# A change to a kernel

A Trainium2 kernel in raw Bass. Each change is traced through the code before it is run; then its result is given, and at the end why.

## The inputs

From the reference program:

~~~python
D_MODEL = 2048
BATCH = 1
SEQ = 256
DEPTH = 1
CHUNK = 64
PLE_DIM = 256
DN_HEADS = 16
DN_HEAD_DIM = 128
DN_WIDTH = DN_HEADS * DN_HEAD_DIM
SHORT_CONV = 4
CONV_CH = D_MODEL
CONV_KERNEL = 31
N_BRANCHES = 2
EPS = 1e-6
IN_SIZES = (3 * DN_WIDTH,
            DN_WIDTH,
            DN_HEADS,
            DN_HEADS,
            2 * CONV_CH,
            CONV_CH,
            N_BRANCHES * D_MODEL)
IN_COLS = sum(IN_SIZES)
DEPTH_2 = 2
N_MEM = 256
N_A_LAYERS = DEPTH_2 // 2
N_B_LAYERS = DEPTH_2 - N_A_LAYERS
HEAD_DIM = 128
MIX_WIDTH = D_MODEL
MEM_HEADS = 4
MEM_WIDTH = MEM_HEADS * HEAD_DIM
BRANCH_WIDTH = MIX_WIDTH - MEM_WIDTH
POOL_WINDOWS = (2, 4, 8, 16)
N_POOL_GROUPS = len(POOL_WINDOWS)
POOL_GROUP = BRANCH_WIDTH // N_POOL_GROUPS
MOBA_HEADS = BRANCH_WIDTH // HEAD_DIM
MOBA_BLOCK = 256
MOBA_TOPK = 3
Q_CHUNK = 64
IN_WIDTH = 2 * BRANCH_WIDTH + 2 * MEM_WIDTH
DEEPNORM_ALPHA = (2 * DEPTH_2) ** 0.25
DEEPNORM_BETA = (8 * DEPTH_2) ** -0.25
LN_EPS = 1e-5
def setup_inputs(seed=0):
    out = dict(first_inputs(seed))
    for name, value in second_inputs(seed + 1).items():
        if name != "x":
            out[name + "_2"] = value
    return out
def setup_inputs(seed=0):
    import zlib
    import numpy as np
    out = dict(_drawn_inputs(seed))
    spreads = {}
    factors = {'b_gate': 8.0,
     'b_dw': 3.751,
     'ln_g': 2.9,
     'ln_b': 8.0,
     'pool_scale_2': 23.804,
     'g_dn_out': 2.844,
     'mem_2': 3.883,
     'w_mem_kv_2': 3.765}
    for name, (base, spread) in spreads.items():
        noise = np.random.default_rng([zlib.crc32(name.encode()), seed]).standard_normal(out[name].shape)
        drawn = base * np.exp(spread * noise) if base else spread * noise
        out[name] = __import__('jax').numpy.asarray(drawn.astype(out[name].dtype))
    for name, factor in factors.items():
        out[name] = (out[name] * factor).astype(out[name].dtype)
    return out
~~~

## The kernel

This version passes the check below. Parts that the changes do not touch are left out, as marked.

~~~python
from contextlib import ExitStack
import numpy as np
import concourse.bass as bass
from concourse import mybir
F32 = mybir.dt.float32
F32R = mybir.dt.float32r
ALU = mybir.AluOpType
ACT = mybir.ActivationFunctionType
AX = mybir.AxisListType
P = 128
D = 2048
S = 256
TT = S // P
KC = D // P
NB = 512
UNITS = 4
UK = KC // UNITS
# ... lines 18 to 23 left out
PG = 384
# ... lines 25 to 27 left out
COL_A, COL_BA, COL_B = 0, 4 * D, 4 * D + 2 * HEADS
COL_GATE_B = COL_B + 4 * D
# ... lines 30 to 36 left out
BLK_PLE = BLK_MEM_V0 + 1
BLK_MEM1 = BLK_PLE + 4
# ... lines 39 to 73 left out
def program(nc, t, out, ctx):
# ... lines 75 to 82 left out
    gate_a_dram = nc.dram_tensor("gate_a_tanh", (S, D), F32, kind="Internal").ap()
    gate_b_dram = nc.dram_tensor("gate_b_tanh", (S, D), F32, kind="Internal").ap()
# ... lines 85 to 90 left out
    spot = [17 * kib]
    def sb(name, shape, dt=F32):
        h = nc.alloc_sbuf_tensor_at(name, shape, dt, offset=spot[0])
        spot[0] += (4 * int(np.prod(shape[1:])) + 31) // 32 * 32
        assert spot[0] <= nc.sbuf_usable_end
        return h
# ... lines 97 to 100 left out
    raw = sb("raw", [P, UNITS, UK, NB])
    w_hi = sb("w_hi", [P, 2, UK, NB], F32R)
    w_lo = sb("w_lo", [P, 2, UK, NB], F32R)
    in_hi = sb("in_hi", [P, KC, S], F32R)
    in_lo = sb("in_lo", [P, KC, S], F32R)
    at_a = spot[0]
    oa_hi = sb("oa_hi", [P, KC, S], F32R)
    oa_lo = sb("oa_lo", [P, KC, S], F32R)
    at_b = spot[0]
# ... lines 110 to 119 stand in the diff
    ln_eps = sb("ln_eps", [P, 1])
    halfpow = sb("halfpow", [P, 8])
    pool_eps = sb("pool_eps", [P, 4])
    at_g = spot[0]
    spot[0] = at_a
    x_cols = sb("x_cols", [P, KC, S])
    x_sq = sb("x_sq", [P, KC, S])
    assert spot[0] <= at_b
    spot[0] = at_b
# ... lines 129 to 136 left out
    spot[0] = at_b
    gc_b = sb("gc_b", [P, TT * HEADS, P])
    proj = sb("proj", [P, TT, NB])
# ... lines 140 to 143 left out
    spot[0] = at_g
# ... lines 145 to 156 left out
    assert spot[0] <= nc.sbuf_usable_end
    spot[0] = at_a
    sv_u = sb("sv_u", [P, SUB, SUB])
    bproj = sb("bproj", [P, TT, NB])
# ... lines 161 to 165 left out
    assert spot[0] <= at_a + 16 * kib
    spot[0] = at_a + 16 * kib
# ... lines 168 to 173 left out
    assert spot[0] <= at_a + 28 * kib
    spot[0] = at_a + 28 * kib
    kq4 = sb("kq4", [P, GROUP, 2, P])
    assert spot[0] <= at_b
    spot[0] = at_b
# ... lines 179 to 183 left out
    assert spot[0] <= at_b + 32 * kib
    spot[0] = at_g
    gst = sb("gst", [P, 2, TT, NB])
    zs4 = sb("zs4", [P, GROUP, TT, P])
    o_t = sb("o_t", [P, TT, GROUP, P])
    spot[0] = at_b
    zb = sb("zb", [P, KC, S])
    ub = sb("ub", [P, KC, S])
    spot[0] = at_a
    mem_hi = sb("mem_hi", [P, KC, S], F32R)
# ... lines 194 to 200 stand in the diff
    kT1 = sb("kT1", [P, MOBA_HEADS, S])
    v1_ = sb("v1_", [P, TT, 3 * NB])
    mqT1 = sb("mqT1", [P, MEM_HEADS, S])
# ... lines 204 to 212 stand in the diff
    spot[0] = at_g
    mkT = sb("mkT", [P, 2, MEM_HEADS, S])
    mv = sb("mv", [P, 2, TT, NB])
    spot[0] = at_g
    ln_b0a = sb("ln_b0a", [P, D // 2])
    spot[0] = at_g + 8 * kib
    ln_b0b = sb("ln_b0b", [P, D // 2])
    spot[0] = at_g + 16 * kib
    at_v = spot[0]
    vec = sb("vec", [P, D])
    spot[0] = at_v
    gat_a = sb("gat_a", [P, 2, TT, NB])
    spot[0] = at_v
    mem_cols = sb("mem_cols", [P, 2, 4, S])
    spot[0] = at_v
    bands = sb("bands", [P, TT, len(POOL_WINDOWS), S])
    at_s = spot[0]
# ... lines 230 to 235 stand in the diff
    sqb = sb("sqb", [P, 2, 4, S])
    mub = sb("mub", [P, S])
    rsb = sb("rsb", [P, S])
    spot[0] = at_s
    gat_b = sb("gat_b", [P, 2, TT, NB])
    spot[0] = at_s
# ... lines 242 to 246 left out
    zneg = sb("zneg", [P, GROUP, P])
    oss = sb("oss", [P, TT * GROUP])
    orn = sb("orn", [P, TT * GROUP])
    usum = sb("usum", [P, S])
# ... lines 251 to 271 stand in the diff
    ones = const[:, K_ONE:K_ONE + P]
    level5 = const[:, K_LVL5:K_LVL5 + P]
    def both(x):
        return x.unsqueeze(1).broadcast_to([P, TT, P])
    sem = nc.alloc_semaphore
# ... lines 277 to 281 left out
    names = ("chan_in", "gain_in", "x_in0", "x_in1", "cols_hi", "cols_lo", "x_summed", "ba_in", "consts_in", "x_ss", "x_rms",
# ... lines 283 to 294 left out
    for n in ("gb_tanh", "mean_ready", "centred", "squared", "sq_summed", "var_done",
              "rstd_ready", "ln_scaled", "ln_affine", "ln_tanh", "ln_silu", "ln_gated", "ub_hi_done", "ub_lo_done",
              "gat_loaded0", "gat_loaded1", "mix_ready", "mem_loaded0", "mem_loaded1", "mem_saved", "mem_back", "vec_loaded", "heads_done",
              "heads_taken", "mo_summed", "mo_scaled", "ms_ready", "ms_rms", "x_added",
              "wpp_loaded", "e_done", "pr_ready",
              "pool_done", "pool_ready", "pw_loaded0", "pw_loaded1", "pw_ready",
# ... lines 301 to 306 left out
    def reach(eng, which, value):
        if not isinstance(value, int) or value > 0:
            eng.wait_ge(which, value)
# ... lines 310 to 312 left out
    def load_heads(sp, blk, base, h, behind={}):
        for u in range(UNITS):
            reach(sp, lo_ready[u], UK * blk)
            for g in range(4):
                sp.dma_start(raw[:, u, :, g * P:(g + 1) * P],
                             w_in[:, u * UK:(u + 1) * UK, bass.ds(base + g * D + h * P, P)]).then_inc(w_loaded[u], 16)
            for transfers in behind.get(u, ()):
                transfers(sp)
    def load_block(sp, blk, w, col):
        for u in range(UNITS):
            load_unit(sp, blk, u, w[:, u * UK:(u + 1) * UK, bass.ds(col, NB)])
# ... lines 324 to 332 left out
    def hi_piece(act, blk, q):
# ... lines 334 to 344 left out
        act.activation(piece(blk, q)[0], raw[:, u, q % UK], ACT.Copy).then_inc(hi_ready[u], 1)
    def lo_piece(dve, blk, q):
# ... lines 347 to 349 left out
        dve.tensor_tensor(lo, raw[:, u, q % UK], hi.bitcast(F32), ALU.subtract).then_inc(lo_ready[u], 1)
# ... lines 351 to 354 left out
    def pe_block(pe, blk, parity, hi, lo, between=None):
        for q in range(KC):
# ... lines 357 to 360 left out
            for tile in range(TT):
                o = pairs[parity][:, tile]
                xh, xl = hi[:, q, tile * P:(tile + 1) * P], lo[:, q, tile * P:(tile + 1) * P]
                wh, wl = w_hi[:, u % 2, q % UK], w_lo[:, u % 2, q % UK]
                pe.matmul(o, xh, wh, start=(q == 0), stop=False)
                pe.matmul(o, xh, wl, start=False, stop=False)
                mm = pe.matmul(o, xl, wh, start=False, stop=(q == KC - 1))
# ... lines 368 to 373 left out
    def pe_last_block(pe, blk, parity, hi, lo):
        reach(pe, psum_free, blk - 1)
        for tile in range(TT):
            o = pairs[parity][:, tile]
            for q in range(KC):
                if tile == 0:
                    pe.wait_ge(lo_ready[q // UK], UK * blk + q % UK + 1)
                xh, xl = hi[:, q, tile * P:(tile + 1) * P], lo[:, q, tile * P:(tile + 1) * P]
                wh, wl = piece(blk, q)
                pe.matmul(o, xh, wh, start=(q == 0), stop=False)
                pe.matmul(o, xh, wl, start=False, stop=False)
                mm = pe.matmul(o, xl, wh, start=False, stop=(q == KC - 1))
            mm.then_inc(psum_ready, 1)
    def act_block(act, blk, between=None):
# ... lines 388 to 395 left out
    def dve_block(dve, blk, between=None, pieces_after=EVENLY):
        for hs in range(2 * KC):
# ... lines 398 to 403 left out
    def keys_pe(pe, h, hs):
# ... lines 405 to 412 left out
        if hs == 19:
# ... lines 414 to 419 left out
            for tile in range(TT):
                own = slice(tile * P, (tile + 1) * P)
                mm = pe.matmul(RA[:, tile * S:(tile + 1) * S], conv[:, 1, own], conv[:, 0:2, own], start=True, stop=True)
            mm.then_inc(s["kk_done"], 1)
    def keys_act(act, h, par, hs):
        if hs == 0:
# ... lines 426 to 428 left out
            act.activation(proj[:, 0], pairs[par][:, 0], ACT.Copy, scale=x_rms[:, 0:1])
            act.activation(proj[:, 1], pairs[par][:, 1], ACT.Copy, scale=x_rms[:, 1:2]).then_inc(psum_free, 1)
# ... lines 431 to 433 left out
        if hs == 5:
# ... lines 435 to 438 left out
            for c in range(3):
                ins = act.activation(conv[:, c], conv_in[:, c, 0:S], ACT.Copy, scale=cw[:, 0, c:c + 1])
# ... lines 441 to 444 left out
        if hs == 20:
# ... lines 446 to 450 left out
            act.activation(tok[:, 0].rearrange("p c n -> p (c n)"), QA[:, 0:3 * P], ACT.Copy)
            act.activation(tok[:, 1].rearrange("p c n -> p (c n)"), QB[:, 0:3 * P], ACT.Copy)\
# ... lines 453 to 492 left out
        if hs in (7, 10, 13):
# ... lines 494 to 518 left out
    def scores_dve(dve, h, par, hs):
# ... lines 520 to 528 left out
        if hs == 3:
# ... lines 530 to 533 left out
            for tile in range(TT):
                ins = dve.tensor_scalar(dexp[:, tile], gc_b[:, bass.ds(tile * HEADS + h, 1)].rearrange("p a n -> p (a n)"),
                                        hst[:, par, 4 + tile:5 + tile], 0.0, ALU.subtract, ALU.min)
# ... lines 537 to 540 left out
        if hs == 11:
            dve.wait_ge(s["kk_done"], h + 1)
            dve.wait_ge(s["decay_ready"], h + 1)
            for tile in range(TT):
                ins = dve.scalar_tensor_tensor(ap[:, par, tile], RA[:, tile * S:(tile + 1) * S].rearrange("p (c n) -> p c n", c=2),
# ... lines 546 to 561 left out
    def solve_stage_act(act):
        act.wait_ge(s["sv_loaded"], 16 * 8)
        act.wait_ge(s["ap_ready"], HEADS)
        act.activation(RA[:, :], sv_u[:, 0:16].rearrange("p r i -> p (r i)"), ACT.Copy)
        act.activation(RB[:, 0:15 * 16].rearrange("p (r i) -> p r i", r=15), sv_u[:, 16:31, 16:32], ACT.Copy)\
           .then_inc(s["sv_copied"], 1)
    def solve_dve(dve, n):
        j, last = divmod(n, 2)
        rows, after = j + 1, SUB - 1 - j
        part = RB[:, S:S + rows * after].rearrange("p (r i) -> p r i", r=rows)
# ... lines 572 to 576 left out
        if not last:
            u = RA[:, SUB * j + j + 1:SUB * (j + 1)] if j < 16 else RB[:, 16 * (j - 16) + j - 15:16 * (j - 15)]
            ins = dve.tensor_tensor(part, sv_w[:, 0:rows, j:j + 1].broadcast_to([P, rows, after]),
                                    u.unsqueeze(1).broadcast_to([P, rows, after]), ALU.mult)
        else:
            w = sv_w[:, 0:rows, j + 1:SUB]
            ins = dve.tensor_tensor(w, w, part, ALU.subtract)
        ins.then_inc(s["sv_step"], 1)
    def solve_turn_act(act):
        act.wait_ge(s["sv_step"], SOLVE_STEPS)
        act.activation(sv_u[:, :, :], sv_w[:, :, :].rearrange("p r i -> p i r"), ACT.Copy).then_inc(s["sv_copied"], 1)
# ... lines 588 to 594 left out
        to = (tt4, t4)[k]
# ... lines 596 to 619 left out
        for which, names in (("rule_on_pe", ON_PE), ("rule_on_act", ON_ACT), ("rule_on_dve", ON_DVE)):
            if name in names:
                return s[which], len(names) * g + names.index(name) + 1
    def rule_pe(pe, g, hs):
        at_of = lambda h, tile: ap4[:, g % 2, h, tile, 1]
        qk_of = lambda h, tile: ap4[:, g % 2, h, tile, 0]
        if hs == 2:
# ... lines 627 to 629 left out
            for tile in range(TT):
                for h in range(GROUP):
                    mm = pe.matmul(four_of((RA, RB)[tile])[:, h], at_of(h, tile), t4[:, tile, h], start=True, stop=True)
                mm.then_inc(s["rule_on_pe"], 1)
        if hs == 5:
            reach(pe, s["tt_zeroed"], 2 * g)
            for tile in range(TT):
                pe.wait_ge(*step(f"x_ready{tile}", g))
                for h in range(GROUP):
                    mm = pe.matmul(four_of((RA, RB)[tile])[:, h], x5[:, tile, h], tt4[:, tile, h], start=True, stop=True)
                mm.then_inc(s["rule_on_pe"], 1)
        for tile, at in ((0, 7), (1, 17)):
            if hs == at:
# ... lines 643 to 647 left out
                for h in range(GROUP):
                    mm = pe.matmul(four_of(RA)[:, h], tt4[:, tile, h], vbk4[:, h, 0] if tile == 0 else r1[:, h],
                                   start=(h == 0), stop=True, skip_group_check=True)
                mm.then_inc(s["rule_on_pe"], 1)
            if hs == at + 2:
# ... lines 653 to 655 left out
                for h in range(GROUP):
                    mm = pe.matmul(four_of(RB)[:, h], at_of(h, tile), y2z[:, h], start=True, stop=True)
                mm.then_inc(s["rule_on_pe"], 1)
            if hs == at + 4:
                pe.wait_ge(*step(f"z_ready{tile}", g))
                for h in range(GROUP):
                    mm = pe.matmul(four_of(RA)[:, h], tt4[:, tile, h], zneg[:, h], start=False, stop=True, skip_group_check=True)
# ... lines 663 to 697 left out
    def rule_act(act, g, hs):
        for tile, at in ((0, 8), (1, 18)):
            if hs == at:
                act.wait_ge(*step(f"y_done{tile}", g))
                reach(act, *step(*(("z_done0", g) if tile else ("z_done1", g - 1))))
                act.activation(y2z[0:64].rearrange("p h n -> p (h n)"), RA[0:64, :], ACT.Copy).then_inc(s["rule_on_act"], 1)
            if hs == at + 2:
                act.wait_ge(*step(f"z_done{tile}", g))
                reach(act, *step(*(("v_done0", g) if tile else ("v_done1", g - 1))))
                act.activation(zneg[64:P].rearrange("p h n -> p (h n)"), RB[64:P, :], ACT.Copy, scale=-1.0).then_inc(s["rule_on_act"], 1)
        if hs == 14:
            act.wait_ge(*step("s1_done", g))
            reach(act, *step("qs1_done", g - 1))
            act.activation(s1[:, :, :].rearrange("p h n -> p (h n)"), RB[:, :], ACT.Copy).then_inc(s["rule_on_act"], 1)
# ... lines 712 to 721 left out
    def oa_act(act, g, hs):
        if hs == 10:
            if g == 1:
                act.wait_ge(s["ubz_stored"], 16 * KC)
            for c in range(2):
                act.wait_ge(s["og_cols"], 2 * g + c + 1)
                at = GROUP * g + 2 * c
                act.activation(oa_hi[:, at:at + 2].rearrange("p k n -> p (k n)"), (QA, QB)[c][:, :], ACT.Copy).then_inc(s["oa_hi_done"], 1)
# ... lines 730 to 745 left out
    def rule_dve(dve, g, hs):
        if hs == 3:
            reach(dve, *step("o_summed", g - 1))
            for tile in range(TT):
                dve.wait_ge(*step(f"x_done{tile}", g))
                dve.tensor_tensor(x5[:, tile], four_of((RA, RB)[tile]), each(level5), ALU.mult).then_inc(s["rule_on_dve"], 1)
        if hs == 6:
            reach(dve, s["tt_zeroed"], 2 * g)
            for tile in range(TT):
                dve.wait_ge(*step(f"d_done{tile}", g))
                dve.tensor_tensor(tt4[:, tile], four_of((RA, RB)[tile]), tt4[:, tile], ALU.add).then_inc(s["rule_on_dve"], 1)
        for tile, at in ((0, 12), (1, 22)):
            if hs == at:
# ... lines 759 to 763 left out
                dve.tensor_copy(vn[:, :, :], four_of(RA)).then_inc(s["rule_on_dve"], 1)
# ... lines 765 to 768 left out
        if hs == 16:
            dve.wait_ge(*step("ks1_done", g))
            for h in range(GROUP):
                ins = dve.scalar_tensor_tensor(r1[:, h], four_of(RA)[:, h], head_all[:, GROUP * g + h, 9:10], vbk4[:, h, 1],
                                               ALU.mult, ALU.add)
            ins.then_inc(s["rule_on_dve"], 1)
        if hs == 24:
            dve.wait_ge(*step("o_done1", g))
            dve.wait_ge(*step("oq_ready", g))
            dve.tensor_tensor(o_t[:, 1], four_of(RB), oq[:, :, :], ALU.add).then_inc(s["rule_on_dve"], 1)
# ... lines 779 to 792 left out
    def oa_dve(dve, g, hs):
        if hs == 11:
            if g == 1:
                dve.wait_ge(s["gate_a_stored"], 16 * KC)
            for c in range(2):
                dve.wait_ge(s["oa_hi_done"], 2 * g + c + 1)
                at = GROUP * g + 2 * c
                dve.tensor_tensor(oa_lo[:, at:at + 2].rearrange("p k n -> p (k n)"), (QA, QB)[c][:, :],
                                  oa_hi[:, at:at + 2].rearrange("p k n -> p (k n)").bitcast(F32), ALU.subtract)\
# ... lines 802 to 821 left out
    def group_act(act, j, par, hs):
        if hs == 0:
            act.wait_ge(psum_ready, BLK_B + j + 1)
            reach(act, s["glu_ready"], j)
            act.activation(bproj[:, 0], pairs[par][:, 0], ACT.Copy, scale=x_rms[:, 0:1])
            act.activation(bproj[:, 1], pairs[par][:, 1], ACT.Copy, scale=x_rms[:, 1:2]).then_inc(psum_free, 1)
        if hs == 3:
            act.wait_ge(s["gate_biased"], j + 1)
            reach(act, s["gate_a_stored"], 16 * j)
            act.activation(bth[:, :, :, :].rearrange("p t c n -> p t (c n)"), bproj[:, :, P:NB], ACT.Tanh, scale=0.5)\
               .then_inc(s["b_tanh"], 1)
        if hs == 10:
            act.wait_ge(s["b_cols"], j + 1)
            reach(act, s["u_ready"], j - 1)
            act.activation(upad[:, par, LONG - 1:LONG - 1 + S], QA[:, 0:S], ACT.Copy, scale=0.5)
            reach(act, s["ubz_stored"], 16 * (j - 1))
            act.activation(ubz[:, par, 0], QA[:, S:2 * S], ACT.Copy, scale=0.25)\
               .then_inc(s["b_cols_taken"], 1)
        if hs in ACT_TAP_AT:
# ... lines 841 to 846 left out
            act.activation(tap[:, n % 2], upad[:, par, k:k + S], ACT.Copy, scale=cwl[:, k:k + 1])\
# ... lines 848 to 871 left out
    def group_dve(dve, j, par, hs):
        if hs == 0:
            dve.wait_ge(psum_free, BLK_B + j + 1)
            dve.wait_ge(s["bg_loaded"], 16 * j + 16)
            dve.tensor_tensor(bproj[:, :, 3 * P:NB], bproj[:, :, 3 * P:NB], both(bg[:, :]), ALU.add)\
# ... lines 877 to 917 left out
    def b_buffers_pool(pool):
        pool.wait_ge(s["cols_lo"], KC // 2)
# ... lines 920 to 924 left out
    def rule_buffers_pool(pool):
# ... lines 926 to 933 left out
        pool.dma_start(vec[:, :], t["b_gate"][0, D:2 * D].partition_broadcast(P)).then_inc(s["vec_loaded"], 16)
    BANKS = (QA, QB, RA, RB)
# ... lines 936 to 944 left out
    def turn_act(act, base, hi, factor=1.0, groups=range(KC // 2)):
        for g in groups:
            act.wait_ge(s["turned"], base + g + 1)
            act.activation(hi[:, 2 * g:2 * g + 2].rearrange("p k n -> p (k n)"), BANKS[(base + g) % 4][:, :], ACT.Copy, scale=factor)\
               .then_inc(s["turned_hi"], 1)
    def turn_dve(dve, base, hi, lo, factor=1.0, groups=range(KC // 2)):
        for g in groups:
            dve.wait_ge(s["turned_hi"], base + g + 1)
            dve.scalar_tensor_tensor(lo[:, 2 * g:2 * g + 2].rearrange("p k n -> p (k n)"), BANKS[(base + g) % 4][:, :], factor,
                                     hi[:, 2 * g:2 * g + 2].rearrange("p k n -> p (k n)").bitcast(F32),
                                     ALU.mult, ALU.subtract).then_inc(s["turned_lo"], 1)
    def split_x_act(act, groups):
        for g in groups:
            act.wait_ge(s[f"x_in{g // 4}"], 16)
            for k in (2 * g, 2 * g + 1):
                ins = act.activation(in_hi[:, k], x_cols[:, k], ACT.Copy, scale=chan[:, CH_GPRE + k:CH_GPRE + k + 1])
            ins.then_inc(s["cols_hi"], 1)
    def split_x_dve(dve, groups):
        for g in groups:
            dve.wait_ge(s["cols_hi"], g + 1)
            for k in (2 * g, 2 * g + 1):
                ins = dve.scalar_tensor_tensor(in_lo[:, k], x_cols[:, k], chan[:, CH_GPRE + k:CH_GPRE + k + 1], in_hi[:, k].bitcast(F32),
                                               ALU.mult, ALU.subtract)
            ins.then_inc(s["cols_lo"], 1)
# ... lines 969 to 977 left out
    def columns_loads_pool(pool):
        pool.wait_ge(s["cols_hi"], 2)
        pool.dma_start(const[:, :], t["shape_constants"]).then_inc(s["consts_in"], 16)
        pool.wait_ge(s["cols_hi"], KC // 2)
# ... lines 982 to 998 left out
        to, other, n, squares = SQUARE_SUMS[step]
# ... lines 1000 to 1006 left out
    def decays_first_pe(pe, g):
        if g == 0:
            pe.wait_ge(s["ba_on_dve"], 1)
        pe.wait_ge(s["cols_lo"], g + 1)
# ... lines 1011 to 1016 left out
    def decays_turn_pe(pe):
        pe.wait_ge(s["ba_on_dve"], 2)
        pe.wait_ge(s["consts_in"], 64)
        for tile in range(TT):
            mm = pe.transpose(RB[:, tile * 2 * HEADS:(tile + 1) * 2 * HEADS], baT[:, tile * P:(tile + 1) * P],
# ... lines 1022 to 1028 left out
    def means_dve(dve):
        dve.wait_ge(s["x_ss"], 5)
        dve.tensor_scalar(small[:, 2:4], QA[:, 0:TT], 1.0 / D, EPS, ALU.mult, ALU.add).then_inc(s["x_rms"], 1)
# ... lines 1032 to 1037 left out
    def start_act(act):
# ... lines 1039 to 1044 left out
        act.activation(ba_hi[:, :, :], ba_raw[:, :, :], ACT.Copy).then_inc(s["ba_split"], 1)
# ... lines 1046 to 1075 left out
    def decays_first_dve(dve):
        dve.wait_ge(s["ba_split"], 1)
        dve.tensor_tensor(ba_lo[:, :, :], ba_raw[:, :, :], ba_hi[:, :, :].bitcast(F32), ALU.subtract)\
           .then_inc(s["ba_on_dve"], 1)
    def decays_dve(dve):
# ... lines 1081 to 1090 left out
        for tile in range(TT):
            bank = RB[:, tile * 2 * HEADS:(tile + 1) * 2 * HEADS]
# ... lines 1093 to 1120 left out
        dve.tensor_tensor(v(1), QB[:, 0:2 * HEADS], v(0), ALU.subtract).then_inc(s["gc_copied"], 1)
# ... lines 1122 to 1129 left out
    VEC_GATE, VEC_POST, VEC_PLE, VEC_BANDS, VEC_LN0, VEC_MASK, VEC_LN1 = (16 * n for n in (1, 3, 5, 6, 9, 10, 12))
    whole = lambda x: (lambda tile, k: x[:, tile, k * P:(k + 1) * P])
    four = lambda a: a.rearrange("p k n -> p (k n)")
    cols = lambda n: slice(n * NB, (n + 1) * NB)
    row = lambda x: x.unsqueeze(1).broadcast_to([P, 4, S])
    tiles = lambda x, n: x.unsqueeze(1).broadcast_to([P, TT, n])
    TURN_Y, TURN_X1, TURN_X2, TURN_M0, TURN_H1, TURN_M1 = 0, 8, 16, 24, 32, 40
# ... lines 1137 to 1142 stand in the diff
    def norm_b_pe(pe, at):
        at -= LN0
        if at == MEAN_AT:
            pe.wait_ge(s["u_added"], KC)
# ... lines 1147 to 1152 left out
    def norm_b_act(act, at):
        at -= LN0
        if at == MEAN_AT + 1:
            act.wait_ge(s["var_done"], 1)
            act.activation(mub[:, :], QA[:, 0:S], ACT.Copy, scale=1.0 / D).then_inc(s["mean_ready"], 1)
# ... lines 1158 to 1162 left out
        if at == RSTD_AT - 1:
            act.wait_ge(s["var_done"], 5)
            act.activation(rsb[:, :], QB[:, 0:S], ACT.Sqrt, scale=1.0 / D, bias=eps_col[:, :]).then_inc(s["mean_ready"], 1)
# ... lines 1166 to 1177 left out
        if at - 10 in SCALE_AT:
            c = SCALE_AT.index(at - 10)
            act.wait_ge(s["ln_gated"], c + 1)
            act.activation(ub_hi[:, 4 * c:4 * c + 4], ub[:, 4 * c:4 * c + 4], ACT.Copy).then_inc(s["ub_hi_done"], 1)
    def norm_b_dve(dve, at):
        at -= LN0
        if at in CENTRE_AT:
# ... lines 1185 to 1187 left out
            dve.tensor_tensor(ub[:, 4 * c:4 * c + 4], ub[:, 4 * c:4 * c + 4], row(mub[:, :]), ALU.subtract)\
# ... lines 1189 to 1218 left out
        if at - 12 in SCALE_AT:
            c = SCALE_AT.index(at - 12)
            dve.wait_ge(s["ub_hi_done"], c + 1)
            dve.tensor_tensor(ub_lo[:, 4 * c:4 * c + 4], ub[:, 4 * c:4 * c + 4], ub_hi[:, 4 * c:4 * c + 4].bitcast(F32),
                              ALU.subtract).then_inc(s["ub_lo_done"], 1)
    def mem_head(layer, m):
        q = (mqT0, mqT1)[layer]
        return q[:, m], mkT[:, layer, m], lambda tile: mv[:, layer, tile, m * P:(m + 1) * P], False, 3 * NB + m * P
# ... lines 1227 to 1233 left out
        for blk, first, n in ATT_AT.values():
# ... lines 1235 to 1242 left out
    def attend_pe(pe, i, hs, second):
        q, k, v, causal, to = ATTEND[i]
        if second and hs == 1:
            pe.wait_ge(s["probs_ready"], i + 1)
            reach(pe, s["probT_ready"], i)
            for tile in range(TT):
                at, keys = score_span(causal, tile)
                for c in range(at, at + keys, P):
                    mm = pe.transpose(RB[:, c:c + P], sc[:, c:c + P], ident)
# ... lines 1252 to 1262 left out
        if not second and hs == 4:
            reach(pe, s["scores_masked"], i)
            if i == 0:
                pe.wait_ge(s["heads_taken"], 6)
                pe.wait_ge(s["pw_ready"], len(POOL_WINDOWS))
# ... lines 1268 to 1273 left out
            for tile in range(TT):
                at, keys = score_span(causal, tile)
                mm = pe.matmul(RA[:, at:at + keys], q[:, tile * P:(tile + 1) * P], k[:, 0:keys], start=True, stop=True)
            mm.then_inc(s["scores_done"], 1)
    def attend_act(act, i, hs, second):
        to = ATTEND[i][4]
        mx, sums, inv = st[:, 48:50], st[:, 50:52], st[:, 52:54]
        if second and hs == 4:
            act.wait_ge(s["attended"], i + 1)
            act.wait_ge(s["sums_inverted"], i + 1)
            for tile in range(TT):
                ins = act.activation(mo[:, tile, to:to + P], QA[:, tile * P:(tile + 1) * P], ACT.Copy, scale=inv[:, tile:tile + 1])
# ... lines 1286 to 1294 left out
    def attend_dve(dve, i, hs, second):
# ... lines 1296 to 1298 left out
        if second and hs == 1:
            dve.wait_ge(s["probs_turned"], i + 1)
            reach(dve, s["attended"], i)
            dve.tensor_copy(probT[:, 0:n], RB[:, 0:n]).then_inc(s["probT_ready"], 1)
        if not second and hs == 4:
            dve.wait_ge(s["scores_done"], i + 1)
            reach(dve, s["probs_turned"], i)
            if causal:
                dve.wait_ge(s["vec_loaded"], VEC_MASK)
                dve.scalar_tensor_tensor(sc[:, 0:n], RA[:, 0:n], RSQ, mask[:, 0:n], ALU.mult, ALU.add).then_inc(s["scores_masked"], 1)
            else:
                dve.tensor_scalar(sc[:, 0:n], RA[:, 0:n], RSQ, None, ALU.mult).then_inc(s["scores_masked"], 1)
# ... lines 1311 to 1330 left out
        if hs in (2, 4):
# ... lines 1332 to 1341 left out
    def heads_act(act, n, stage, to, hs, blk):
        if hs == 0:
# ... lines 1344 to 1347 left out
            for tile in range(TT):
                ins = act.activation(stage[:, tile], pairs[blk % 2][:, tile], ACT.Copy)
            ins.then_inc(psum_free, 1)
        if hs in (2, 4):
# ... lines 1352 to 1355 left out
            act.activation(to(r), QB[:, :].rearrange("p (m n) -> p m n", m=2), ACT.Copy).then_inc(s["heads_taken"], 1)
    RMS = {BLK_OUT: (0, 1.0 / D, EPS, 1.0), BLK_PLE: (1, 0.25 / D, EPS, 0.5)}
    def rms_pool(pool, n):
        _, by, eps, factor = list(RMS.values())[n]
# ... lines 1360 to 1365 left out
    def rms_dve(dve, n):
# ... lines 1367 to 1371 left out
        dve.wait_ge(s["vec_loaded"], VEC_POST)
# ... lines 1373 to 1388 left out
    def ln_dve(dve, layer, lnv):
# ... lines 1390 to 1395 left out
        dve.wait_ge(s["vec_loaded"], (VEC_LN0, VEC_LN1)[layer])
    def ln_first_dve(dve, layer, lnv, c):
        for tile in range(TT):
            x = xr[:, tile, cols(c)]
            ins = dve.scalar_tensor_tensor(x, x, small[:, 28 + 2 * tile:29 + 2 * tile], lnv[0][c],
                                           ALU.subtract, ALU.mult)
# ... lines 1402 to 1430 left out
    def gate_dve(dve, blk, hs):
        stage = stage0 if blk < BLK_KV else stage1
        n = GATES[blk]
        if hs == 5:
# ... lines 1435 to 1439 left out
            if n < 3:
                dve.wait_ge(s["pw_ready"], 4)
# ... lines 1442 to 1445 left out
            else:
                dve.wait_ge(s["att_ready"], len(ATTEND))
            dve.wait_ge(psum_free, blk + 1)
            x = mo[:, :, cols(n % 4)]
# ... lines 1450 to 1455 stand in the diff
            if r == 0:
                pe.wait_ge(psum_free, BLK_IN0 + 3)
                pe.wait_ge(s["vec_loaded"], VEC_BANDS)
            reach(pe, s["pool_ready"], r - 1)
            for m in range(2):
                c = 2 * r + m
                for tile in range(TT):
                    first, end = tile * P, min(tile * P + P + max(POOL_WINDOWS), S)
                    mm = pe.matmul((RA, RB)[r % 2][:, m * S + first:m * S + end], u0[:, tile, c * P:(c + 1) * P],
                                   bands[:, tile, c // 3, first:end], start=(m == 0 and tile == 0), stop=(tile == TT - 1),
                                   skip_group_check=True)
            mm.then_inc(s["pool_done"], 1)
# ... lines 1468 to 1487 stand in the diff
            dve.wait_ge(s[f"pw_loaded{g % 2}"], 32 * (g // 2 + 1))
            for tile in range(TT):
                ins = dve.tensor_tensor(mo[:, tile, g * PG:(g + 1) * PG], (RA, RB)[tile][:, 0:PG], pscale[:, g % 2], ALU.mult)
            ins.then_inc(s["pw_ready"], 1)
# ... lines 1492 to 1505 left out
    def beside_pe(pe, blk, hs):
# ... lines 1507 to 1516 left out
        if blk in Y_TURNS and hs == 4:
# ... lines 1518 to 1521 left out
            heads_pe(pe, n, stage, hs, blk - 1)
        if blk in X_TURNS and hs >= 12 and hs % 2 == 0 and hs < 28:
            g = (hs - 12) // 2
            n, base = X_TURNS[blk]
# ... lines 1526 to 1537 stand in the diff
            turn_pe(pe, TURN_H1, whole(xr), lambda g: pe.wait_ge(s["ln_done"], g // 2 + 1), range(g, g + 1))
        if blk == BLK_KV and hs == 20:
            pe.wait_ge(s["turned_lo"], TURN_H1 + 8)
        if blk in OWN and hs in OWN_AT:
            own_pe(pe, blk, OWN_AT[hs])
        if blk in OWN and hs % 4 == 3 and hs < 28:
# ... lines 1544 to 1546 left out
    def before_pe(pe, blk):
# ... lines 1548 to 1551 left out
        if blk == BLK_MEM_K0:
            pe.wait_ge(s["cols_lo"], MEM_COLS + 8)
        if blk == BLK_OUT:
            pe.wait_ge(s["turned_lo"], TURN_X1)
        if blk == BLK_PLE:
# ... lines 1557 to 1563 left out
        if blk in OWN:
# ... lines 1565 to 1569 left out
        if blk in (BLK_MEM_K0, BLK_MEM_V0, BLK_MEM1, BLK_MEM_V1):
# ... lines 1571 to 1573 left out
        for blk in range(BLK_GB, BLK_END):
# ... lines 1575 to 1579 left out
    def beside_act(act, blk, hs):
# ... lines 1581 to 1584 left out
        if blk in (BLK_GB, BLK_GB + 1) and hs == 8:
# ... lines 1586 to 1606 left out
        if blk in Y_TURNS and hs == 4:
            n, base = Y_TURNS[blk]
            turn_act(act, base, in_hi, factor=0.5, groups=range(2 * n, 2 * n + 2))
        if blk in MEM_SPLITS and hs in MEM_AT:
            g = MEM_SPLITS[blk] + MEM_AT.index(hs)
            act.wait_ge(s[f"mem_loaded{g // 2 % 2}"], 16 * (g // 4 + 1))
            act.activation(mem_hi[:, 2 * g:2 * g + 2], mem_cols[:, g // 2 % 2, 2 * (g % 2):2 * (g % 2) + 2], ACT.Copy)\
               .then_inc(s["cols_hi"], 1)
# ... lines 1615 to 1617 left out
        if done in (BLK_MEM_V0, BLK_MEM_V1, BLK_KV + 3, BLK_KV + 4, BLK_KV + 5) and hs == 0:
            ready(act, done)
            for tile in range(TT):
# ... lines 1621 to 1624 left out
                ins = act.activation(to, pairs[done % 2][:, tile], ACT.Copy)
            ins.then_inc(psum_free, 1)
        if BLK_OUT <= done < BLK_OUT + 4:
            n = done - BLK_OUT
            if hs == 0:
                ready(act, done)
                for tile in range(TT):
                    ins = act.activation(mo[:, tile, cols(n)], pairs[done % 2][:, tile], ACT.Copy)
# ... lines 1633 to 1636 left out
                    reach(act, s["mo_summed"], 2 * n + tile)
                    act.activation(junk2[:, :], mo[:, tile, cols(n)], ACT.Square,
                                   accum_out=small[:, 8 + 4 * tile + n:9 + 4 * tile + n]).then_inc(s["mo_summed"], 1)
        if blk in X_TURNS and hs >= 12 and hs % 2 == 0 and hs < 28:
            g = (hs - 12) // 2
# ... lines 1642 to 1647 stand in the diff
            for tile in range(TT):
                ins = act.activation(u0[:, tile, cols(done - BLK_IN0)], pairs[done % 2][:, tile], ACT.Copy)
            ins.then_inc(psum_free, 1)
        pool_act(act, blk, hs)
        if done in GATES:
            gate_act(act, done, hs)
        if (blk, hs) in H_TURNS:
            turn_act(act, TURN_H1, in_hi, groups=range(H_TURNS[blk, hs], H_TURNS[blk, hs] + 1))
        if blk in OWN and hs in OWN_AT:
            own_act(act, blk, OWN_AT[hs])
        attention(at, lambda i, h, second: attend_act(act, i, h, second))
    def ple_act(act, done, hs):
        n = done - BLK_PLE
# ... lines 1661 to 1674 left out
        if blk in OWN:
            own_act(act, blk, 0)
    def tail_act(act):
        for blk in range(BLK_GB, BLK_END):
# ... lines 1679 to 1684 left out
    def beside_dve(dve, blk, hs):
# ... lines 1686 to 1689 left out
        if blk in (BLK_GB, BLK_GB + 1):
            group_last_dve(dve, KC - 2 + blk - BLK_GB, (blk - BLK_GB) % 2, hs)
        if BLK_GB <= done < BLK_GB + 4 and hs == 0:
            n = done - BLK_GB
            ready(dve, done)
            if n == 0:
                dve.wait_ge(s["vec_loaded"], VEC_GATE)
# ... lines 1697 to 1727 left out
        if blk in Y_TURNS and hs == 4:
            n, base = Y_TURNS[blk]
            turn_dve(dve, base, in_hi, in_lo, factor=0.5, groups=range(2 * n, 2 * n + 2))
        if blk in MEM_SPLITS and hs in MEM_AT:
            g = MEM_SPLITS[blk] + MEM_AT.index(hs)
            dve.wait_ge(s["cols_hi"], MEM_COLS + g + 1)
            dve.tensor_tensor(mem_lo[:, 2 * g:2 * g + 2], mem_cols[:, g // 2 % 2, 2 * (g % 2):2 * (g % 2) + 2],
                              mem_hi[:, 2 * g:2 * g + 2].bitcast(F32), ALU.subtract).then_inc(s["cols_lo"], 1)
        if BLK_OUT <= done < BLK_OUT + 4 and hs == 4:
            n = done - BLK_OUT
            dve.wait_ge(s["mo_summed"], 2 * n + 2)
            if n == 0:
                dve.wait_ge(s["vec_loaded"], VEC_POST)
            dve.tensor_tensor(mo[:, :, cols(n)], mo[:, :, cols(n)], tiles(vec[:, cols(n)], NB), ALU.mult)\
               .then_inc(s["mo_scaled"], 1)
        if blk in X_TURNS and hs == 8:
            rms_dve(dve, X_TURNS[blk][0])
        if blk in X_TURNS and hs >= 12 and hs % 2 == 0 and hs < 28:
            g = (hs - 12) // 2
# ... lines 1747 to 1752 stand in the diff
        if blk == BLK_MEM_V1 and hs == 0:
            res_dve(dve, blk - 1, 3, 0)
            ln_dve(dve, 0, LNV[0])
        if (blk, hs) in LN0_AT:
# ... lines 1757 to 1759 left out
        if (blk, hs) in H_LATER:
            turn_dve(dve, TURN_H1, in_hi, in_lo, groups=range(H_LATER[blk, hs], H_LATER[blk, hs] + 1))
        if blk in OWN and hs in OWN_AT:
# ... lines 1763 to 1767 left out
    def ple_dve(dve, done, hs):
        n = done - BLK_PLE
        if hs == 1:
            dve.wait_ge(psum_free, done + 1)
            dve.wait_ge(s["e_done"], n + 1)
            dve.wait_ge(s["x_added"], 4)
            for tile in range(TT):
                ins = dve.scalar_tensor_tensor(mo[:, tile, cols(n)], stage0[:, tile], 1.0, (RA, RB)[tile][:, :],
                                               ALU.add, ALU.mult)
            ins.then_inc(s["pr_ready"], 1)
        if hs == 4:
            dve.wait_ge(s["mo_summed"], 8 + 2 * n + 2)
            if n == 0:
                dve.wait_ge(s["vec_loaded"], VEC_PLE)
            dve.tensor_tensor(mo[:, :, cols(n)], mo[:, :, cols(n)], tiles(vec[:, cols(n)], NB), ALU.mult)\
               .then_inc(s["mo_scaled"], 1)
    def before_dve(dve, blk):
        if blk in OWN:
            own_dve(dve, blk, 0)
    def tail_dve(dve):
        for blk in range(BLK_GB, BLK_END):
# ... lines 1789 to 1792 left out
    def end_dve(dve, tile):
        blk = BLK_END - 1
# ... lines 1795 to 1807 left out
        dve.wait_ge(s["vec_loaded"], VEC_LN1)
        first = lambda c: dve.scalar_tensor_tensor(x[:, cols(c)], x[:, cols(c)], small[:, 28 + 2 * tile:29 + 2 * tile], lnv(0, c),
                                                   ALU.subtract, ALU.mult).then_inc(s["ln_gain"], 1)
# ... lines 1811 to 1819 left out
    def tail_pool(pool):
# ... lines 1821 to 1837 left out
        after(gate_a_stored=16 * KC)
# ... lines 1839 to 1845 left out
        after(ubz_loaded=16)
        reload(ub, 1, 1)
        after(ubz_loaded=32)
# ... lines 1849 to 1851 left out
        after(ubz_loaded=48)
        reload(zb, 0, 1)
        after(ub_hi_done=4, ln_gated=4)
        after(gb_stored=64)
# ... lines 1856 to 1863 left out
        for c in (2, 3):
            after(cols_lo=MEM_COLS + 2 * (c - 1))
            mem(c)
        pool.wait_ge(psum_ready, BLK_MEM_K0)
        load(xr[:, :, :], tokens(t["x"][0]), "vec_loaded")
        after(cols_lo=MEM_COLS + 8)
        load(vec[:, :], row_of(t["g_post"][0]), "vec_loaded")
        after(cols_lo=MEM_COLS + 8)
# ... lines 1872 to 1876 left out
        after(mo_scaled=4)
        load(vec[:, :], row_of(t["g_ple"][0]), "vec_loaded")
        load(pT[:, :, :], t["p"], "vec_loaded")
        for n in range(4):
            after(e_done=n)
            load(wpp[:, :, :], t["w_ple_proj"][0].rearrange("(k p) n -> p k n", p=P)[:, :, cols(n)], "wpp_loaded")
        rms_pool(pool, 1)
        after(mo_scaled=8)
        load(bands[:, :, :, :], t["pool_bands"].rearrange("(t p) g n -> p t g n", p=P), "vec_loaded")
        pool.wait_ge(psum_ready, BLK_IN0)
        for g in range(len(POOL_WINDOWS)):
            after(e_done=4, pool_done=POOLED + max(g - 1, 0) if g else 0)
            load(pool_w[g % 2][:, :, :], t["pool_w_2"][0, g].rearrange("(k p) n -> p k n", p=P), f"pw_loaded{g % 2}")
            if g >= 2:
                after(pw_ready=g - 1)
            load(pscale[:, g % 2], row_of(t["pool_scale_2"][0, g * PG:(g + 1) * PG]), f"pw_loaded{g % 2}")
        after(pool_done=POOLED + 4)
        load(vec[:, :], row_of(t["ln_g_2"][0]), "vec_loaded")
        after(attended=MEM_HEADS, pw_ready=len(POOL_WINDOWS))
        for c, to in enumerate((ln_b0a, ln_b0b)):
            load(to[:, :], row_of(t["ln_b_2"][0, c * D // 2:(c + 1) * D // 2]), "vec_loaded")
        for i, to in enumerate((mem_hi, mem_lo)):
# ... lines 1899 to 1902 left out
        after(pool_done=POOLED + 4, ln_gain=4)
        load(mask[:, :], t["causal_mask"], "vec_loaded")
        after(mixed_ready=8, attended=len(ATTEND))
        load(ln_vec_a[:, 0], row_of(t["ln_g_2"][1]), "vec_loaded")
        load(ln_vec_a[:, 1], row_of(t["ln_b_2"][1]), "vec_loaded")
    SOURCES = [(w_in, COL_GATE_B + n * NB) for n in range(4)]
    SOURCES += [(square[w], n * NB) for w in ("w_br_a", "w_br_b") for n in range(4)]
    SOURCES += [(w_mem[0], 0)] + [(square["w_out"], n * NB) for n in range(4)] + [(w_mem[0], NB)]
    SOURCES += [(square["w_ple_gate"], n * NB) for n in range(4)] + [(w_mem[1], 0)]
    SOURCES += [(w_in2[0], n * NB) for n in IN_ORDER] + [(w_out2[0], n * NB) for n in range(4)]
    SOURCES += [(w_mem[1], NB)] + [(w_kv, n * NB) for n in range(6)]
    SOURCES += [(w_in2[1], n * NB) for n in IN_ORDER] + [(w_out2[1], n * NB) for n in range(4)]
    assert len(SOURCES) == BLK_END - BLK_GB
    def tail_sp(sp):
        for blk, (w, col) in enumerate(SOURCES, BLK_GB):
            g = blk - BLK_GB
            for u in range(UNITS):
                load_unit(sp, blk, u, w[:, u * UK:(u + 1) * UK, bass.ds(col, NB)])
# ... lines 1921 to 2091 left out
def kernel(**inputs):
# ... lines 2093 to 2104 left out
    out = nc.dram_tensor("out_0_dram", (1, S, D), F32, kind="ExternalOutput").ap()
# ... lines 2106 to 2108 left out
~~~

## The check

Each version is built for the chip and then run in the instruction-level simulator with its race detector on. The run must end, and the outputs must be finite and agree with the reference within bounds. A version can fail by a data race, a semaphore race, a deadlock, NaN or inf, wrong values, a read of memory that it has not written, or a refusal by the build. The simulator fills memory that was never written with NaN and refuses most reads of bytes that still belong to an earlier tile. The race detector takes semaphore waits and drains, with what follows from them, as order. Queue order serves between TensorE's matmuls and transposes, except in the row-tile case below; on another engine it does not order a compute instruction's write after an earlier compute instruction's read, whatever the distance. It also counts as data races, when nothing orders them, two engines on one PSUM bank and 32-partition quadrant, reads included; two matmuls from different row tiles of one tiling mode into one bank and quadrant; and two Pool instructions in which different Q7 cores both read or both write the same 16 partitions, the cores being counted from each operand's start partition. A wait on an engine's compute instruction covers its earlier compute instructions. Most reads of SBUF or PSUM bytes last written under another tensor's name are refused, padding included.

## Change 1, to the kernel above

~~~diff
--- before.py
+++ after.py
@@ -110,10 +110,16 @@
     ub_hi = sb("ub_hi", [P, KC, S], F32R)
     ub_lo = sb("ub_lo", [P, KC, S], F32R)
     const = sb("const", [P, K_END])
+    at_c = spot[0]
     chan = sb("chan", [P, CH_END])
     head_all = sb("head_all", [P, HEADS, 12])
     q_ss = sb("q_ss", [P, HEADS, TT])
     half_g = sb("half_g", [P, P])
+    at_m = spot[0]
+    spot[0] = at_c
+    wpp_hi = sb("wpp_hi", [P, 2, NB], F32R)
+    assert spot[0] <= at_m
+    spot[0] = at_m
     small = sb("small", [P, 64])
     x_rms = small[:, 4:4 + TT]
     eps_col = sb("eps_col", [P, 1])
@@ -194,7 +200,7 @@
     mem_lo = sb("mem_lo", [P, KC, S], F32R)
     spot[0] = at_a
     u0 = sb("u0", [P, TT, 3 * NB])
-    pooled = sb("pooled", [P, 12, S])
+    pooled_lo = sb("pooled_lo", [P, 12, S], F32R)
     mqT0 = sb("mqT0", [P, MEM_HEADS, S])
     pscale = sb("pscale", [P, 2, PG])
     spot[0] = at_a
@@ -204,9 +210,14 @@
     stage1 = sb("stage1", [P, TT, NB])
     assert spot[0] <= at_b
     spot[0] = at_a
+    pool_hi_even = sb("pool_hi_even", [P, 3, PG], F32R)
+    pool_hi_odd = sb("pool_hi_odd", [P, 3, PG], F32R)
+    spot[0] = at_a
     ln_vec_a = sb("ln_vec_a", [P, 2, D])
     spot[0] = at_b
     mo = sb("mo", [P, TT, D])
+    spot[0] = at_b
+    pooled_hi = sb("pooled_hi", [P, TT, D], F32R)
     xr = sb("xr", [P, TT, D])
     spot[0] = at_g
     mixf = sb("mixf", [P, TT, D])
@@ -230,6 +241,8 @@
     spot[0] = at_v
     pool_w_odd = sb("pool_w_odd", [P, 3, PG])
     spot[0] = at_v
+    pool_lo_odd = sb("pool_lo_odd", [P, 3, PG], F32R)
+    spot[0] = at_v
     qT1 = sb("qT1", [P, MOBA_HEADS, S])
     mask = sb("mask", [P, 3 * P])
     spot[0] = at_s
@@ -251,21 +264,28 @@
     assert spot[0] <= nc.sbuf_usable_end
     spot[0] = at_s
     stage0 = sb("stage0", [P, TT, NB])
+    at_p = spot[0]
     wpp = sb("wpp", [P, 2, NB])
     pT = sb("pT", [P, 2, S])
+    spot[0] = at_p
+    wpp_lo = sb("wpp_lo", [P, 2, NB], F32R)
+    pT_lo = sb("pT_lo", [P, 2, S], F32R)
     junk2 = sb("junk2", [P, NB])
     spot[0] = at_s + 4096
     pool_w_even = sb("pool_w_even", [P, 3, PG])
+    spot[0] = at_s + 4096
+    pool_lo_even = sb("pool_lo_even", [P, 3, PG], F32R)
     sc = sb("sc", [P, TT * S])
     probT = sb("probT", [P, TT * S])
     st = sb("st", [P, 96])
     sgst = st[:, 0:TT * 4 * 6]
+    pT_hi = sb("pT_hi", [P, 2, S], F32R)
     assert spot[0] <= nc.sbuf_usable_end
     spot[0] = at_g
     end_hi = sb("end_hi", [P, 2, UK, NB], F32R)
     end_lo = sb("end_lo", [P, 2, UK, NB], F32R)
     assert spot[0] <= at_s + 4096 + 4 * 3 * PG
-    pool_w = [pool_w_even, pool_w_odd]
+    pool_w, pool_hi, pool_lo = [pool_w_even, pool_w_odd], [pool_hi_even, pool_hi_odd], [pool_lo_even, pool_lo_odd]
     pairs = [nc.alloc_psum_tensor(f"pair{i}", [P, TT, NB], F32) for i in range(2)]
     QA, QB, RA, RB = (nc.alloc_psum_tensor(n, [P, NB], F32) for n in ("QA", "QB", "RA", "RB"))
     ident, triu = const[:, K_ID:K_ID + P], const[:, K_TRI:K_TRI + P]
@@ -1137,6 +1157,8 @@
     Y_TURNS = {BLK_Y + 5 + n: (n, TURN_Y) for n in range(4)}
     MEM_AT = (10, 13, 16, 19)
     MEM_SPLITS, MEM_COLS = {BLK_Y + 6: 0, BLK_Y + 7: 4}, KC // 2
+    PLE_COLS = MEM_COLS + 8
+    POOL_COLS = PLE_COLS + 4
     X_TURNS = {BLK_MEM_V0: (0, TURN_X1), BLK_MEM1: (1, TURN_X2)}
     LN0 = 32 * (BLK_Y - BLK_GB)
     MEAN_AT, CENTRE_AT, RSTD_AT, SCALE_AT = 14, (34, 38, 56, 60), 68, (70, 82, 94, 106)
@@ -1450,6 +1472,9 @@
             dve.tensor_tensor(x, x, stage[:, :, :], ALU.mult).then_inc(s["mixed_ready"], 1)
     POOL_BLK, MAP_BLK = BLK_IN0 + 3, BLK_IN0 + 4
     POOLED = 6
+    POOL_SPLIT = {(POOL_BLK, 28): 0, (MAP_BLK, 4): 1, (MAP_BLK, 13): 2, (MAP_BLK, 21): 3}
+    def pooled_hi_of(r):
+        return pooled_hi[:, :, 2 * r * P:(2 * r + 2) * P].rearrange("p t (m n) -> p m t n", m=2)
     def pool_pe(pe, blk, hs):
         if blk == POOL_BLK and hs >= 4 and hs % 4 == 0 and hs < 28:
             r = hs // 4 - 1
@@ -1468,20 +1493,42 @@
         if blk == MAP_BLK and hs % 8 == 2:
             g = hs // 8
             pe.wait_ge(s["pool_ready"], 6)
-            pe.wait_ge(s[f"pw_loaded{g % 2}"], 32 * (g // 2 + 1))
+            pe.wait_ge(s["cols_lo"], POOL_COLS + g + 1)
             reach(pe, s["pw_ready"], g)
             for tile in range(TT):
+                o = (RA, RB)[tile][:, 0:PG]
                 for k in range(3):
-                    mm = pe.matmul((RA, RB)[tile][:, 0:PG], pooled[:, 3 * g + k, tile * P:(tile + 1) * P], pool_w[g % 2][:, k],
-                                   start=(k == 0), stop=(k == 2))
+                    c = 3 * g + k
+                    xh, xl = pooled_hi[:, tile, c * P:(c + 1) * P], pooled_lo[:, c, tile * P:(tile + 1) * P]
+                    wh, wl = pool_hi[g % 2][:, k], pool_lo[g % 2][:, k]
+                    pe.matmul(o, xh, wh, start=(k == 0), stop=False)
+                    pe.matmul(o, xh, wl, start=False, stop=False)
+                    mm = pe.matmul(o, xl, wh, start=False, stop=(k == 2))
             mm.then_inc(s["pool_done"], 1)
     def pool_act(act, blk, hs):
         if blk == POOL_BLK and hs >= 4 and hs % 4 == 0 and hs < 28:
             r = hs // 4 - 1
             act.wait_ge(s["pool_done"], r + 1)
-            act.activation(pooled[:, 2 * r:2 * r + 2].rearrange("p c n -> p (c n)"), (RA, RB)[r % 2][:, :], ACT.Copy)\
-               .then_inc(s["pool_ready"], 1)
+            act.activation(pooled_hi_of(r), (RA, RB)[r % 2][:, :].rearrange("p (m t n) -> p m t n", m=2, t=TT), ACT.Copy)\
+               .then_inc(s["cols_hi"], 1)
+        if (blk, hs) in POOL_SPLIT:
+            g = POOL_SPLIT[blk, hs]
+            act.wait_ge(s["pool_done"], POOLED)
+            act.wait_ge(s[f"pw_loaded{g % 2}"], 32 * (g // 2 + 1))
+            reach(act, s["pw_ready"], g - 1)
+            act.activation(pool_hi[g % 2][:, :, :], pool_w[g % 2][:, :, :], ACT.Copy).then_inc(s["cols_hi"], 1)
     def pool_dve(dve, blk, hs):
+        if blk == POOL_BLK and hs >= 5 and hs % 4 == 1 and hs < 29:
+            r = hs // 4 - 1
+            dve.wait_ge(s["cols_hi"], POOL_COLS + r + 1)
+            dve.tensor_tensor(pooled_lo[:, 2 * r:2 * r + 2].rearrange("p m (t n) -> p m t n", t=TT),
+                              (RA, RB)[r % 2][:, :].rearrange("p (m t n) -> p m t n", m=2, t=TT),
+                              pooled_hi_of(r).bitcast(F32), ALU.subtract).then_inc(s["pool_ready"], 1)
+        if (blk, hs - 2) in POOL_SPLIT:
+            g = POOL_SPLIT[blk, hs - 2]
+            dve.wait_ge(s["cols_hi"], POOL_COLS + POOLED + g + 1)
+            dve.tensor_tensor(pool_lo[g % 2][:, :, :], pool_w[g % 2][:, :, :], pool_hi[g % 2][:, :, :].bitcast(F32), ALU.subtract)\
+               .then_inc(s["cols_lo"], 1)
         if blk == MAP_BLK and hs % 8 == 2:
             g = hs // 8
             dve.wait_ge(s["pool_done"], POOLED + g + 1)
@@ -1526,12 +1573,15 @@
             turn_pe(pe, base, whole(xr), lambda g: pe.wait_ge(s["x_added"], 4 * n + g // 2 + 1), range(g, g + 1))
         if BLK_PLE <= blk < BLK_PLE + 4 and hs == 16:
             n = blk - BLK_PLE
-            pe.wait_ge(s["vec_loaded"], VEC_PLE)
-            pe.wait_ge(s["wpp_loaded"], 16 * (n + 1))
+            pe.wait_ge(s["cols_lo"], PLE_COLS + n + 1)
             reach(pe, s["pr_ready"], n)
             for tile in range(TT):
+                o = (RA, RB)[tile][:, :]
                 for k in range(2):
-                    mm = pe.matmul((RA, RB)[tile][:, :], pT[:, k, tile * P:(tile + 1) * P], wpp[:, k], start=(k == 0), stop=(k == 1))
+                    xh, xl = pT_hi[:, k, tile * P:(tile + 1) * P], pT_lo[:, k, tile * P:(tile + 1) * P]
+                    pe.matmul(o, xh, wpp_hi[:, k], start=(k == 0), stop=False)
+                    pe.matmul(o, xh, wpp_lo[:, k], start=False, stop=False)
+                    mm = pe.matmul(o, xl, wpp_hi[:, k], start=False, stop=(k == 1))
             mm.then_inc(s["e_done"], 1)
         if (blk, hs) in H_TURNS:
             g = H_TURNS[blk, hs]
@@ -1642,6 +1692,14 @@
             turn_act(act, X_TURNS[blk][1], in_hi, groups=range(g, g + 1))
         if BLK_PLE <= done < BLK_PLE + 4:
             ple_act(act, done, hs)
+        if BLK_PLE <= blk < BLK_PLE + 4 and hs == 6:
+            n = blk - BLK_PLE
+            if n == 0:
+                act.wait_ge(s["vec_loaded"], VEC_PLE)
+                act.activation(pT_hi[:, :, :], pT[:, :, :], ACT.Copy)
+            act.wait_ge(s["wpp_loaded"], 16 * (n + 1))
+            reach(act, s["e_done"], n)
+            act.activation(wpp_hi[:, :, :], wpp[:, :, :], ACT.Copy).then_inc(s["cols_hi"], 1)
         if BLK_IN0 <= done < BLK_IN0 + 3 and hs == 0:
             ready(act, done)
             act.wait_ge(s["mem_saved"], 64)
@@ -1747,6 +1805,12 @@
             turn_dve(dve, X_TURNS[blk][1], in_hi, in_lo, groups=range(g, g + 1))
         if BLK_PLE <= done < BLK_PLE + 4:
             ple_dve(dve, done, hs)
+        if BLK_PLE <= blk < BLK_PLE + 4 and hs == 8:
+            n = blk - BLK_PLE
+            dve.wait_ge(s["cols_hi"], PLE_COLS + n + 1)
+            if n == 0:
+                dve.tensor_tensor(pT_lo[:, :, :], pT[:, :, :], pT_hi[:, :, :].bitcast(F32), ALU.subtract)
+            dve.tensor_tensor(wpp_lo[:, :, :], wpp[:, :, :], wpp_hi[:, :, :].bitcast(F32), ALU.subtract).then_inc(s["cols_lo"], 1)
         pool_dve(dve, blk, hs)
         if done in GATES:
             gate_dve(dve, done, hs)
~~~

### Trace

1. The hunks in order:
 - `wpp_hi` (4096 B) laid over `chan`, `head_all`, `q_ss`, `half_g` with an assert, `spot[0]` restored to `at_m`.
 - `pooled` replaced by `pooled_lo` (same size, F32R).
 - `pool_hi_even/odd` at `at_a`; `pooled_hi` over `mo` at `at_b`.
 - `pool_lo_odd` over `pool_w_odd`; `wpp_lo`, `pT_lo` over `wpp`, `pT`; `pool_lo_even` over `pool_w_even`; `pT_hi` after `st`.
 - Constants `PLE_COLS`, `POOL_COLS`, `POOL_SPLIT`, `pooled_hi_of`.
 - `pool_pe`, `pool_act`, `pool_dve`: hi/lo pooling map on RA/RB, with `cols_hi`, `cols_lo`, `pool_ready`.
 - PLE matmul in three F32R products; new ACT step at hs 6, DVE step at hs 8.

2. Layout. `pT_lo` ends where `pT` ended, so `junk2` stays put. `pool_lo_even` is 3*384*4 = 4608 B, like `pool_w_even`, so `sc` stays. `xr` still follows a 16384 B tensor. From `at_s`: `stage0` 0..4096, `wpp` to 8192, `pT` to 10240, `junk2` to 12288; `sc` 8704..10752, `probT` to 12800, `st` to 13184, `pT_hi` 13184..15232. `pT_hi` therefore meets none of the tensors of the PLE phase. The total against `sbuf_usable_end` needs lines 18-23 and 39-73, which are left out; no sum is possible. The `wpp_hi` assert needs 4096 B from `chan` + 768 + 128 + 512, so `chan` must have about 672 columns; `CH_END` is left out. These two asserts remain open.

3. Are `chan`, `head_all`, `q_ss` or `half_g` read after BLK_PLE begins? Printed uses are the x split, `rule_dve` (`head_all`) and the first half of the work. The first overwrite is ACT at (BLK_PLE, 6), after `vec_loaded` 80, which follows `mo_scaled` 4 and so the Y and OUT blocks. No printed line reads them later; the left-out lines cannot settle it further.

4. Counts. `MEM_COLS` = 8, and mem splits add 8, so `PLE_COLS` = 16 and `POOL_COLS` = 20. `cols_hi`: PLE n gives 17..20, DVE waits 16+n+1. Pool r gives 21..26, DVE waits 20+r+1. Splits give 27..30, DVE waits 20+6+g+1. `cols_lo`: PLE 17..20, PE waits 16+n+1; splits 21..24, PE waits 20+g+1. The printed increments on each come from one engine in this order. They agree.

5. PLE, n = 0. ACT waits `vec_loaded` 80, writes `pT_hi`, waits `wpp_loaded` 16, writes `wpp_hi`. DVE waits `cols_hi` 17, which covers the earlier `pT_hi`. It then writes `pT_lo` over `pT` and `wpp_lo` over `wpp`. Is the in-place write safe? Input and output have identical addresses and order, and the ACT readers of `pT` and `wpp` completed before `cols_hi` 17. A two-tensor DVE op has no 2-port mode, as the Trainium skill's VectorE page states, so no half runs ahead. PE waits `cols_lo` 17, which covers both writes.

6. PLE, n = 1 to 3. The Pool queue loads `wpp` under `after(e_done=n)`: PE's reads of `wpp_lo` are over, and before them DVE's and ACT's reads of `wpp`. ACT waits `wpp_loaded` 16(n+1) and `e_done` n before rewriting `wpp_hi`. `pT_lo` is written once and `pT` is not read again. `reach(pe, s["pr_ready"], n)` keeps RA and RB free. Could the removed PE waits on `vec_loaded` and `wpp_loaded` matter? Both now reach PE through ACT, DVE and `cols_lo`. Closed.

7. `pooled_hi` over `mo`. ACT writes it from (POOL_BLK, 4). Earlier readers of `mo` are the squares, whose `mo_summed` DVE waits for, DVE's scaling by `vec`, which raises `mo_scaled`, and the residual, which raises `x_added`. `turn_pe` waits `x_added`, and `turn_act` waits `turned` before that. ACT is thus ordered after them, beyond its own queue order.

8. Shapes. RA's columns are m*256 + t*128 + n; `pooled_hi_of(r)` is [P, m, t, n] at column (2r+m)*128 of tile t. PE reads `pooled_hi[:, tile, c*P:(c+1)*P]` with c = 2r+m: the same data. Three free dims on DVE fit `s3s3d3_tt`, the three 3-D patterns that the Trainium skill's page on DVE operands names; the partition is carried apart. Matmul operands are all F32R, 128 by 384 moving, within one bank.

9. Pool rounds. r = 0: PE at hs 4 fills RA; ACT at hs 4 waits `pool_done` 1, reads RA, gives `cols_hi` 21; DVE at hs 5 waits 21, reads RA, gives `pool_ready` 1. ACT and DVE never meet on the bank. r = 2 at hs 12 waits `pool_ready` 1 before RA again. r = 5: hs 24 and 25, and DVE's `hs < 29` admits 5..25, six rounds. The map waits `pool_ready` 6, so RA and RB are drained. DVE at hs 5 depends on PE at hs 4, an earlier position, so no cycle appears.

10. Map splits. g = 0: ACT (POOL,28) waits `pool_done` 6 and `pw_loaded0` 32. `pool_hi_even/odd` cover 9216 B of `u0`, whose last PE read is in `pool_done` 6. DVE (POOL,30) writes `pool_lo_even` in place, PE (MAP,2) waits `cols_lo` 21. g = 1: the load waits `pool_done` 6, so `bands` under `pool_w_odd` is finished; ACT (MAP,4), DVE (MAP,6), PE (MAP,10). g = 2: the load waits `pool_done` 7, so PE has read `pool_lo_even`; the `pscale` load waits `pw_ready` 1 from DVE (MAP,2); ACT (MAP,13) waits `pw_loaded0` 64 and `pw_ready` 1; DVE 15; PE 18. g = 3: load after `pool_done` 8, ACT 21 with `pw_ready` 2, DVE 23, PE 26. Every wait points to an earlier position.

11. Can a wait on `pw_loaded0` at 32 be met by the g = 2 transfers? They need `pool_done` 7, which needs `cols_lo` 21 and so ACT's own wait for the first two. Closed.

12. The map's output. DVE writes `mo[:, tile, 384g:384(g+1)]` over `pooled_hi`. Group g reads c = 3g..3g+2, columns 384g to 384g+383: exactly the same slice, and `pool_done` 6+g+1 precedes the write. Later groups read other columns. Memory attention writes columns from 1536, which `pooled_hi` never fills. No reader of `mo` meets bytes named `pooled_hi`.

13. Later owners. `vec` over `pool_lo_odd` loads after `pool_done` 10. The `mem_hi` reload follows the queue's wait on `pw_ready` 4, past the reads of `pool_hi` and `pooled_lo`. DVE's first write of `pooled_lo` follows `mem_saved` through ACT's `u0` and `cols_hi`.

14. No fault found on printed lines. The riskiest access is the write of `mo` over `pooled_hi`, closed by DVE's wait on `POOLED + g + 1` and the equality of the slices. What stays open are the two space asserts and unseen late reads of `chan`. The forecast is that the version passes.

Verdict before the run: it passes the check (chance of passing: 82 in 100).

### Result

The version passed the check. It also gave the right result on a Trainium2 chip.

## Why change 1 passed

A near version failed with a semaphore race:

~~~text
SemaphoreRace: Activation (I-13989) waits for semaphore $231 pw_loaded0 >= 16, which can be met by Pool (I-20794) (incremented it to 16) and also by Pool (I-20795) (incremented it to 32): on hardware the wait may pass after either.
~~~

From that version to this one:

~~~diff
--- before.py
+++ after.py
@@ -1515,5 +1515,5 @@
             g = POOL_SPLIT[blk, hs]
             act.wait_ge(s["pool_done"], POOLED)
-            act.wait_ge(s[f"pw_loaded{g % 2}"], 32 * (g // 2) + 16)
+            act.wait_ge(s[f"pw_loaded{g % 2}"], 32 * (g // 2 + 1))
             reach(act, s["pw_ready"], g - 1)
             act.activation(pool_hi[g % 2][:, :, :], pool_w[g % 2][:, :, :], ACT.Copy).then_inc(s["cols_hi"], 1)
~~~

The easiest place to break is ACT's new read of `pool_w` in `POOL_SPLIT`. The Pool queue raises `pw_loaded0` by 16 for `pool_w[g % 2]` and by 16 for `pscale[:, g % 2]`. For g = 0 no wait stands between the two, because `after(pw_ready=g - 1)` applies only from g = 2. A value of 16 therefore does not name the transfer that landed.

The near version waited for `32 * (g // 2) + 16`, which is 16 at g = 0. Its message says that the wait can be met by I-20794 and also by I-20795, likely those two loads. This version waits for `32 * (g // 2 + 1)`, the full sum, so both must be complete.

The deciding rule comes from the message: different increments must not be able to meet one wait when nothing orders them. The Trainium skill's DMA page agrees: with two DMAs in flight on one semaphore, an intermediate value does not tell which bytes have landed.

The full count also closes no cycle. At g = 2 ACT waits for 64 at (MAP_BLK, 13). That round's `pscale` load needs `pw_ready` 1, which DVE gives at (MAP_BLK, 2). The group 2 load needs `pool_done` 7, behind `cols_lo` 21 and so behind ACT's first wait.

The trace in hindsight. Steps 10 and 11 decided it: they ran the loads against ACT's waits of 32 and 64 and showed that group 2's transfers cannot arrive before ACT's first wait. Step 11 left implicit that both transfers of a round count, which is what separates 32 from 16. Step 12, which the trace ranked riskiest, also holds: group g reads columns 384g to 384g+383 of `pooled_hi` before the same columns of `mo` are written. Steps 2 and 3 rested on left-out lines. The result settles the open asserts on `wpp_hi` and `sbuf_usable_end`, and shows no late read of `chan`, `head_all`, `q_ss` or `half_g` that the checker refuses.

To carry over. When a new reader waits on a semaphore that two unordered DMA loads raise by 16 each, check that it waits for the full sum of the round, even if it needs only one load, and that the next round's loads stay behind that wait or behind the loads that it counts.
